# Hybrid differential and dilated attention layer with squared-ReLU MLP, two sequences

A Trainium2 kernel in Tile, and a series of changes to it. Each change is traced through the code, then its result is given.

For each of two sequences the kernel runs eight attention units, dilated and differential in turn, then an output projection, a squared-ReLU MLP and a final normalisation. Operands of the large matrix products are split into a high and a low `F32R` part, so TensorE adds two or three products per term into PSUM banks, while ScalarE, VectorE and GpSimd evacuate, exponentiate and split. `together` weaves the score stage of one unit, the value stage of the task before it and the projections of the next unit into one code order by their cost fractions. Results pass between phases through the DRAM tiles `od`, `rx`, `rd` and `yd`. Waits follow from the order in which the code accesses each tile, and slots of a tag are granted in the order of first writes.

## The inputs

The reference program's inputs, by name, type and shape:

~~~text
x_prompt: float32 [1, 1024, 1024]
x_sample: float32 [1, 1024, 1024]
g_mix: float32 [1, 1024]
w_in: float32 [1, 1024, 3072]
lam_qk: float32 [1, 4, 64]
g_diff: float32 [1, 4, 128]
g_dil: float32 [1, 512]
w_out: float32 [1, 1024, 1024]
g_mlp: float32 [1, 1024]
w_up: float32 [1, 1024, 4096]
w_down: float32 [1, 4096, 1024]
g_final: float32 [1024]
~~~

## The kernel

This version passes the check below.

~~~python
import math
from contextlib import ExitStack
import numpy as np
import concourse.bass as bass
import concourse.tile as tile
from concourse import mybir
from concourse.masks import make_identity
from concourse._compat import with_exitstack
F32 = mybir.dt.float32
F32R = mybir.dt.float32r
F16 = mybir.dt.float16
AF = mybir.ActivationFunctionType
ALU = mybir.AluOpType
P = 128
S = 1024
HS = 512
D = 1024
ND = D // P
NB = S // P
NH_A = 4
NH_B = 8
FF = 4096
FC = 256
NFC = FF // FC
EPS = 1e-5
PAUSE = 1.5
LAM_INIT = 0.8 - 0.6 * math.exp(0.0)
PATTERNS = ((128, 1), (512, 4), (2048, 16))
NC = 4
NA = S // NC
HB = P // 2
SW = S + 7 * P
NEG = -1.0e30
BIG = 3.0e38
G_MIX, G_MLP, G_FIN, G_DIFF, G_DIL = 0, 8, 16, 24, 28
@with_exitstack
def hymba_layer(ctx: ExitStack, tc: tile.TileContext, xT0, xT1, gains, lam_qk,
                w_in, w_out, w_up, w_down, strip_a, strip_b, perms, sels, out0, out1):
    nc = tc.nc
    PSUM = bass.MemoryType.PSUM
    DRAM = bass.MemoryType.DRAM
    xTs, outs = (xT0, xT1), (out0, out1)
    cp = ctx.enter_context(tc.tile_pool(name="const", bufs=1))
    dr = ctx.enter_context(tc.tile_pool(name="dram", bufs=1, space=DRAM))
    hp = ctx.enter_context(tc.tile_pool(name="h", bufs=32))
    big = ctx.enter_context(tc.tile_pool(name="big", bufs=8))
    qp = ctx.enter_context(tc.tile_pool(name="q", bufs=12))
    kp = ctx.enter_context(tc.tile_pool(name="k", bufs=4))
    wp = ctx.enter_context(tc.tile_pool(name="w", bufs=4))
    vp = ctx.enter_context(tc.tile_pool(name="v", bufs=3))
    sp = ctx.enter_context(tc.tile_pool(name="strip", bufs=1))
    wt = ctx.enter_context(tc.tile_pool(name="wt", bufs=5))
    lp = ctx.enter_context(tc.tile_pool(name="ln", bufs=2))
    st = ctx.enter_context(tc.tile_pool(name="stat", bufs=8))
    psS = ctx.enter_context(tc.tile_pool(name="psS", bufs=2, space=PSUM))
    psB = ctx.enter_context(tc.tile_pool(name="psB", bufs=4, space=PSUM))
    def bank():
        return psB.tile([P, HS], F32, name="psb", tag="psb")
    ident = cp.tile([P, P], F32, name="ident")
    make_identity(nc, ident)
    ones = cp.tile([P, P], F32, name="ones")
    nc.vector.memset(ones, 1.0)
    perm_a = cp.tile([P, P], F32, name="perm_a")
    nc.sync.dma_start(out=perm_a, in_=perms[0])
    perm_b = cp.tile([P, P], F32, name="perm_b")
    nc.sync.dma_start(out=perm_b, in_=perms[1])
    sel = cp.tile([P, 2, NC], F32, name="sel")
    nc.sync.dma_start(out=sel, in_=sels)
    sel_i, sel_c = sel[:, 0], sel[:, 1]
    eps = cp.tile([P, 1], F32, name="eps")
    nc.vector.memset(eps, EPS)
    g = cp.tile([P, 32], F32, name="g")
    nc.sync.dma_start(out=g, in_=gains)
    g_diff = cp.tile([P, NH_A], F32, name="g_diff")
    nc.vector.tensor_scalar(out=g_diff, in0=g[:, G_DIFF:G_DIFF + NH_A],
                            scalar1=1.0 - LAM_INIT, scalar2=None, op0=ALU.mult)
    lq = lp.tile([P, 4, 64], F32, name="ln", tag="ln")
    nc.sync.dma_start(out=lq, in_=lam_qk.rearrange("(o a) b -> o a b", o=1).broadcast_to((P, 4, 64)))
    lpr = lp.tile([P, 2, 64], F32, name="ln", tag="ln")
    ld = cp.tile([P, 2], F32, name="ld")
    nc.vector.tensor_mul(out=lpr[:, 0, :], in0=lq[:, 0, :], in1=lq[:, 1, :])
    nc.vector.tensor_mul(out=lpr[:, 1, :], in0=lq[:, 2, :], in1=lq[:, 3, :])
    nc.vector.reduce_sum(out=ld, in_=lpr, axis=mybir.AxisListType.X)
    le = cp.tile([P, 2], F32, name="le")
    nc.scalar.activation(out=le, in_=ld, func=AF.Exp)
    lm = cp.tile([P, 1], F32, name="lm")
    nlam = cp.tile([P, 1], F32, name="nlam")
    nc.vector.tensor_sub(out=lm, in0=le[:, 1:2], in1=le[:, 0:1])
    nc.vector.tensor_scalar(out=nlam, in0=lm, scalar1=-LAM_INIT, scalar2=None, op0=ALU.add)
    def b2f(t):
        return t.bitcast(F32)
    def split(src, hi, lo, lo_engine):
        nc.scalar.copy(out=hi, in_=src)
        lo_engine.tensor_sub(out=lo, in0=src, in1=b2f(hi))
    in_q, in_big = (qp, "q", 12), (big, "big", 8)
    def load(src, where=None):
        pool, tag, bufs = where or (wp, "raw", 2)
        t = pool.tile([P, HS], F32, name=tag, tag=tag, bufs=bufs)
        nc.sync.dma_start(out=t, in_=src)
        return t
    def wsplit(src):
        raw = load(src)
        hi = wp.tile([P, HS], F32R, name="whi", tag="whi")
        lo = wp.tile([P, HS], F32R, name="wlo", tag="wlo")
        split(raw, hi, lo, nc.gpsimd)
        return hi, lo
    def rstd(acc, n):
        ps = bank()
        nc.tensor.matmul(out=ps, lhsT=ones, rhs=acc, start=True, stop=True)
        nc.scalar.activation(out=acc, in_=ps, func=AF.Sqrt, bias=eps[:, 0:1], scale=1.0 / n)
        nc.vector.reciprocal(out=acc, in_=acc)
        return acc
    def add_square(acc, t, sq, engine=nc.gpsimd):
        nc.scalar.activation(out=sq, in_=t, func=AF.Square)
        if acc is None:
            return sq
        engine.tensor_add(out=acc, in0=acc, in1=sq)
        return acc
    def new_ln():
        return lp.tile([P, HS], F32, name="ln", tag="ln")
    def new_wt():
        return wt.tile([P, HS], F32, name="wt", tag="wt")
    def split_h(t, lo_engine=nc.gpsimd):
        hi = hp.tile([P, HS], F32R, name="h", tag="h")
        lo = hp.tile([P, HS], F32R, name="h", tag="h")
        split(t, hi, lo, lo_engine)
        return hi, lo
    def scaled(t, gcol, r, out=None):
        nc.vector.scalar_tensor_tensor(out=t if out is None else out, in0=t, scalar=gcol, in1=r, op0=ALU.mult, op1=ALU.mult)
    def mm3(ps, terms):
        n = len(terms)
        for i, (wh, wl, xh, xl) in enumerate(terms):
            nc.tensor.matmul(out=ps, lhsT=wh, rhs=xh, start=i == 0, stop=False)
            nc.tensor.matmul(out=ps, lhsT=wh, rhs=xl, start=False, stop=False)
            nc.tensor.matmul(out=ps, lhsT=wl, rhs=xh, start=False, stop=i == n - 1)
    def halves(t, hf):
        return t[:, hf * HS:(hf + 1) * HS]
    wlist, wdone = [], []
    def weight(n):
        while len(wdone) <= min(n + 1, len(wlist) - 1):
            wdone.append([wsplit(halves(wlist[len(wdone)], i)) for i in range(2)])
        return wdone[n]
    def project_steps(x, n, hf, evac):
        state = {}
        def part(d):
            if d == 0:
                state["ps"] = bank()
            w = weight(n)
            (wh, wl), (xh, xl) = w[d // 4], x[hf][d]
            e = slice(d % 4 * P, (d % 4 + 1) * P)
            for i, (l, r) in enumerate(((wh, xh), (wh, xl), (wl, xh))):
                nc.tensor.matmul(out=state["ps"], lhsT=l[:, e], rhs=r, start=d == 0 and i == 0, stop=d == ND - 1 and i == 2)
        return [(0.65, lambda d=d: part(d)) for d in range(ND)] + [(PAUSE, lambda: evac(state["ps"]))]
    yd = [dr.tile([ND, P, S], F32, name=f"yd{s}") for s in range(2)]
    rd = [dr.tile([2, P, HS], F32, name=f"rd{s}") for s in range(2)]
    rx = dr.tile([2, P, HS], F32, name="rx")
    od = [dr.tile([8, P, S], F32, name=f"od{s}") for s in range(2)]
    LO, HI = slice(0, 64), slice(64, 128)
    def q_steps(x, n, q):
        def evac(ps):
            t4 = [qp.tile([P, HS], F32R, name="q", tag="q") for _ in range(4)]
            for m, (own, oth) in enumerate(((LO, HI), (HI, LO))):
                h, l = t4[2 * m:2 * m + 2]
                nc.scalar.activation(out=h[own], in_=ps[own], func=AF.Copy, scale=-0.125)
                nc.vector.scalar_tensor_tensor(out=l[own], in0=ps[own], scalar=-0.125,
                                               in1=b2f(h)[own], op0=ALU.mult, op1=ALU.subtract)
                nc.scalar.dma_start(out=b2f(h)[oth], in_=b2f(h)[own])
                nc.sync.dma_start(out=b2f(l)[oth], in_=b2f(l)[own])
            for j in range(4):
                q[j].append(t4[j])
        return [st_ for hf in range(2) for st_ in project_steps(x, n, hf, evac)]
    def k_steps(x, n, k):
        def evac(ps, hf):
            if hf == 0:
                k.extend(kp.tile([P, S], F32R, name="k", tag="k") for _ in range(2))
            for m, (own, oth) in enumerate(((LO, HI), (HI, LO))):
                t = halves(k[m], hf)
                nc.scalar.copy(out=t[own], in_=ps[own])
                nc.vector.tensor_sub(out=t[oth], in0=ps[own], in1=b2f(t)[own])
        return [st_ for hf in range(2) for st_ in project_steps(x, n, hf, lambda ps, hf=hf: evac(ps, hf))]
    def vT_steps(x, n, vT):
        def evac(ps, hf):
            if hf == 0:
                vT.append(kp.tile([P, S], F32, name="vT", tag="k"))
            nc.scalar.copy(out=halves(vT[0], hf), in_=ps)
        return [st_ for hf in range(2) for st_ in project_steps(x, n, hf, lambda ps, hf=hf: evac(ps, hf))]
    def v_steps(srcs, v, heads):
        def four(b):
            ps = bank()
            n = len(srcs[b:b + 4])
            for j, src in enumerate(srcs[b:b + 4]):
                nc.tensor.transpose(out=ps[:, j * P:(j + 1) * P], in_=src(), identity=ident)
            pv = ps[:, :n * P].rearrange("p (j h e) -> p j h e", j=n, h=heads)
            vv = v[0].rearrange("p j (h c e) -> p j h c e", h=heads, c=2)[:, b:b + n]
            for h in range(heads):
                nc.scalar.copy(out=vv[:, :, h, 0, :], in_=pv[:, :, h, :])
                nc.vector.tensor_sub(out=vv[:, :, h, 1, :], in0=pv[:, :, h, :], in1=b2f(vv)[:, :, h, 0, :])
        def new():
            v.append(vp.tile([P, NB, 2 * P], F32R, name="v"))
        return [(0.0, new)] + [(0.5 + PAUSE, lambda b=b: four(b)) for b in range(0, len(srcs), 4)]
    def score(ps, p, bias, nm, l):
        nc.vector.tensor_tensor_reduce(out=p, in0=ps, in1=bias, op0=ALU.add, op1=ALU.min,
                                       scale=1.0, scalar=BIG, accum_out=nm)
        nc.scalar.activation(out=p, in_=p, func=AF.Exp, bias=nm, scale=-1.0, accum_out=l)
    def parts(ps, tag="wt", width=HS):
        hi = wt.tile([P, width], F32R, name=tag, tag=tag)
        lo = wt.tile([P, width], F32R, name=tag, tag=tag)
        nc.scalar.copy(out=hi, in_=ps)
        nc.vector.tensor_sub(out=lo, in0=ps, in1=b2f(hi))
        return hi, lo
    class Unit:
        pass
    def diff_steps(x, s, h):
        u = Unit()
        u.s, u.h, u.tasks = s, h, NB // 2
        u.q, u.k, u.v, vT = [[], [], [], []], [], [], []
        n = len(wlist)
        wlist.extend([w_in[8 + h], w_in[h], w_in[4 + h]])
        def strip():
            u.strip = sp.tile([P, SW], F16, name="strip_a")
            nc.sync.dma_start(out=u.strip, in_=strip_a[h])
        steps = vT_steps(x, n, vT)
        steps += v_steps([lambda j=j: vT[0][:, j * P:(j + 1) * P] for j in range(NB)], u.v, 1)
        steps += q_steps(x, n + 1, u.q) + k_steps(x, n + 2, u.k) + [(0.0, strip)]
        return u, steps
    def diff_a(u, n):
        u.w = getattr(u, "w", {})
        todo = []
        for b in range(2):
            i = 2 * n + b
            pm = []
            nm = st.tile([P, 2], F32, name="nm")
            l = st.tile([P, 2], F32, name="l")
            for m in range(2):
                yield 0.45 * b + 0.12 * m
                ps = psS.tile([P, S], F32, name="pss")
                qh, ql = (t[i // 4][:, P * (i % 4):P * (i % 4 + 1)] for t in u.q[2 * m:2 * m + 2])
                for kf in range(2):
                    kk = halves(u.k[m], kf)
                    nc.tensor.matmul(out=halves(ps, kf), lhsT=qh, rhs=kk, start=True, stop=False)
                    nc.tensor.matmul(out=halves(ps, kf), lhsT=ql, rhs=kk, start=False, stop=True)
                p = big.tile([P, S], F32, name="big", tag="big")
                o = P * (7 - i)
                score(ps, p, u.strip[:, o:o + S], nm[:, m:m + 1], l[:, m:m + 1])
                pm.append(p)
            yield 0.45 * b + 0.3
            r = st.tile([P, 2], F32, name="r")
            nc.vector.reciprocal(out=r, in_=l)
            c1 = st.tile([P, 1], F32, name="c1")
            nc.vector.tensor_mul(out=c1, in0=r[:, 1:2], in1=nlam)
            nc.gpsimd.tensor_scalar(out=pm[1], in0=pm[1], scalar1=c1[:, 0:1], scalar2=1.0,
                                    op0=ALU.mult, op1=ALU.mult)
            yield 0.45 * b + 0.42
            nc.vector.scalar_tensor_tensor(out=pm[0], in0=pm[0], scalar=r[:, 0:1], in1=pm[1],
                                           op0=ALU.mult, op1=ALU.add)
            u.w[i] = pm[0]
    def diff_b(u, n):
        ws = [u.w.pop(2 * n), u.w.pop(2 * n + 1)]
        po, v = [], u.v[0]
        def pv(kb, hi, lo):
            if kb == 0:
                po.append(bank())
            reg = po[0][:, :256]
            for j in range(2):
                h, l = (t[:, 256 * j:256 * (j + 1)] for t in (hi, lo))
                first, last = kb + j == 0, kb + j == NB - 1
                nc.tensor.matmul(out=reg, lhsT=v[:, kb + j, :P], rhs=h, start=first, stop=False)
                nc.tensor.matmul(out=reg, lhsT=v[:, kb + j, :P], rhs=l, start=False, stop=False)
                nc.tensor.matmul(out=reg, lhsT=v[:, kb + j, P:], rhs=h, start=False, stop=last)
        ready = None
        for kb in range(0, NB, 2):
            yield 0.05 + 0.1 * kb
            ps = bank()
            for j in range(4):
                nc.tensor.transpose(out=ps[:, j * P:(j + 1) * P], in_=ws[j % 2][:, (kb + j // 2) * P:(kb + j // 2 + 1) * P],
                                    identity=ident)
            t = parts(ps)
            if ready:
                yield 0.1 + 0.1 * kb
                pv(*ready)
            ready = (kb, *t)
        yield 0.85
        pv(*ready)
        yield 0.87
        o = wt.tile([P, HS], F32, name="wt", tag="wt")
        nc.scalar.copy(out=o[:, :256], in_=po[0][:, :256])
        nc.scalar.dma_start(out=od[u.s][u.h][:, 256 * n:256 * (n + 1)], in_=o[:, :256])
    def dil_steps(x, s, pr):
        u = Unit()
        u.s, u.pr, u.tasks = s, pr, 2
        u.q, u.k, u.v1, u.v2, vT = [[], [], [], []], [], [], [], []
        n = len(wlist)
        wlist.extend([w_in[20 + pr], w_in[12 + pr], w_in[16 + pr]])
        def strip():
            u.bias = sp.tile([P, 2, 640], F32, name="strip_b")
            nc.sync.dma_start(out=u.bias, in_=strip_b[:, 2 * pr:2 * pr + 2])
        steps = vT_steps(x, n, vT)
        steps += v_steps([lambda j=j: vT[0][:, P * j - HB:P * j + HB] for j in range(1, NB)], u.v1, 2)
        def ends():
            ps = bank()
            vv = u.v1[0][:, NB - 1].rearrange("p (h c e) -> p h c e", h=2, c=2)
            for j, (rows, cols) in enumerate(((LO, slice(0, P)), (HI, slice(S - P, S)))):
                nc.tensor.transpose(out=ps[:, j * P:(j + 1) * P], in_=vT[0][:, cols], identity=ident)
                pv = ps[rows, j * P:(j + 1) * P].rearrange("p (h e) -> p h e", h=2)
                nc.scalar.copy(out=vv[rows, :, 0], in_=pv)
                nc.vector.tensor_sub(out=vv[rows, :, 1], in0=pv, in1=b2f(vv)[rows, :, 0])
        steps.append((0.3 + PAUSE, ends))
        steps += v_steps([lambda j=j: vT[0][:, j % 2 * HS + j // 2:(j % 2 + 1) * HS:NC] for j in range(NB)],
                         u.v2, 2)
        steps += q_steps(x, n + 1, u.q) + k_steps(x, n + 2, u.k) + [(0.0, strip)]
        return u, steps
    def dil_a(u, m):
        k = u.k[m]
        kc = big.tile([P, S], F32R, name="kc", tag="big")
        nc.scalar.copy(out=kc.rearrange("p (c a) -> p a c", c=NC), in_=b2f(k).rearrange("p (a c) -> p a c", c=NC))
        b1, b2 = u.bias[:, m, :256], u.bias[:, m, 256:]
        s1 = st.tile([P, 2, NB], F32, name="s1", bufs=3)
        s2 = st.tile([P, 2, NB], F32, name="s2", bufs=3)
        p1, p2 = [], []
        for hf in range(2):
            ps = psS.tile([P, S], F32, name="pss")
            pt = big.tile([P, S], F32, name="big", tag="big")
            for b in range(4):
                yield (4 * hf + b) / 32
                i = 4 * hf + b
                k0, k1 = max(P * i - HB, 0), min(P * i + P + HB, S)
                reg = ps[:, 256 * b:256 * b + k1 - k0]
                for n in range(2):
                    nc.tensor.matmul(out=reg, lhsT=u.q[2 * m + n][hf][:, P * b:P * (b + 1)], rhs=k[:, k0:k1],
                                     start=n == 0, stop=n == 1)
                pv = pt[:, 256 * b:256 * b + k1 - k0]
                o = k0 - (P * i - HB)
                score(reg, pv, b1[:, o:o + k1 - k0], s1[:, 0, i:i + 1], s1[:, 1, i:i + 1])
                p1.append(pv)
        for cf in range(2):
            ps = psS.tile([P, S], F32, name="pss")
            pt = big.tile([P, S], F32, name="big", tag="big")
            for b in range(4):
                yield (8 + 4 * cf + b) / 32
                c, h2 = 2 * cf + b // 2, b % 2
                reg = ps[:, 256 * b:256 * (b + 1)]
                for n in range(2):
                    nc.tensor.matmul(out=reg, lhsT=u.q[2 * m + n][h2][:, c::NC],
                                     rhs=kc[:, NA * c:NA * (c + 1)], start=n == 0, stop=n == 1)
                pv = pt[:, 256 * b:256 * (b + 1)]
                o = P * (1 - h2)
                n = 2 * c + h2
                score(reg, pv, b2[:, o:o + 256], s2[:, 0, n:n + 1], s2[:, 1, n:n + 1])
                p2.append(pv)
        def spread(src, nv, mask):
            e = st.tile([P, nv, 2, 4, 4], F32, name=f"e{nv}", bufs=1)
            for v in range(nv):
                nc.vector.tensor_tensor(out=e[:, v], in0=src[v], in1=mask, op=ALU.mult)
            return e
        def cross(e, nv, lhsT, mask):
            ps = bank()[:, :nv * 32]
            nc.tensor.matmul(out=ps, lhsT=lhsT, rhs=e.rearrange("p v h i c -> p (v h i c)"), start=True, stop=True)
            f = st.tile([P, nv, 2, 4, 4], F32, name=f"g{nv}", bufs=1)
            pv = ps.rearrange("p (v h i c) -> p v h i c", v=nv, h=2, i=4)
            for v in range(nv):
                nc.vector.tensor_tensor(out=f[:, v], in0=pv[:, v], in1=mask, op=ALU.mult)
            return f
        shp = (P, 2, 4, 4)
        mi = sel_i.unsqueeze(1).unsqueeze(3).broadcast_to(shp)
        mc = sel_c.unsqueeze(1).unsqueeze(2).broadcast_to(shp)
        s2v = [s2[:, v].rearrange("p (c h) -> p h c", c=NC).unsqueeze(2).broadcast_to(shp) for v in range(2)]
        e = spread(s2v, 2, mi)
        yield 0.62
        f = cross(e, 2, perm_a, mc)
        uu = st.tile([P, 2, NB], F32, name="uu", bufs=2)
        nc.vector.reduce_sum(out=uu, in_=f.rearrange("p v h i c -> p v (h i) c"), axis=mybir.AxisListType.X)
        nM = st.tile([P, NB], F32, name="nM", bufs=2)
        dd = st.tile([P, 2, NB], F32, name="dd", bufs=2)
        nc.vector.tensor_tensor(out=nM, in0=s1[:, 0], in1=uu[:, 0], op=ALU.min)
        nc.vector.tensor_sub(out=dd[:, 0], in0=nM, in1=s1[:, 0])
        nc.vector.tensor_sub(out=dd[:, 1], in0=nM, in1=uu[:, 0])
        nc.scalar.activation(out=dd, in_=dd, func=AF.Exp)
        L = st.tile([P, 2, NB], F32, name="L", bufs=2)
        nc.vector.tensor_mul(out=L[:, 0], in0=dd[:, 0], in1=s1[:, 1])
        nc.vector.tensor_mul(out=L[:, 1], in0=dd[:, 1], in1=uu[:, 1])
        nc.vector.tensor_add(out=L[:, 0], in0=L[:, 0], in1=L[:, 1])
        nc.vector.reciprocal(out=L[:, 0], in_=L[:, 0])
        nc.vector.tensor_mul(out=dd[:, 0], in0=dd[:, 0], in1=L[:, 0])
        nc.vector.tensor_mul(out=dd[:, 1], in0=dd[:, 1], in1=L[:, 0])
        d1 = dd[:, 1].rearrange("p (h i) -> p h i", h=2).unsqueeze(3).broadcast_to(shp)
        e = spread([d1], 1, mc)
        for i in range(NB):
            nc.gpsimd.tensor_scalar(out=p1[i], in0=p1[i], scalar1=dd[:, 0, i:i + 1], scalar2=1.0,
                                    op0=ALU.mult, op1=ALU.mult)
        yield 0.74
        f = cross(e, 1, perm_b, mi)
        f2 = st.tile([P, NC, 2], F32, name="f2", bufs=2)
        nc.vector.reduce_sum(out=f2.rearrange("p c h -> p h c"), in_=f[:, 0].rearrange("p h i c -> p h c i"),
                             axis=mybir.AxisListType.X)
        for b in range(NB):
            nc.gpsimd.tensor_scalar(out=p2[b], in0=p2[b], scalar1=f2[:, b // 2, b % 2:b % 2 + 1], scalar2=1.0,
                                    op0=ALU.mult, op1=ALU.mult)
        u.p1, u.p2 = getattr(u, "p1", {}), getattr(u, "p2", {})
        u.p1[m], u.p2[m] = p1, p2
    def dil_b(u, m):
        p1, p2 = u.p1.pop(m), u.p2.pop(m)
        v1, v2 = u.v1[0], u.v2[0]
        def chunk(i, c):
            if i == 0:
                return p1[i][:, HB:HB + P] if c else p1[i][:, :HB]
            return p1[i][:, P * c:min(P * (c + 1), p1[i].shape[1])]
        vs = slice(m * P, (m + 1) * P)
        o = psS.tile([P, S], F32, name="pss")
        first = [True, True]
        def pv1(va, wa, b0, b1, last):
            bank = b0 // 4
            nc.tensor.matmul(out=o[:, b0 * P:b1 * P], lhsT=va, rhs=wa, start=first[bank], stop=last,
                             skip_group_check=True)
            first[bank] = False
        def band(j, hi, lo):
            for jj in ((j, j + 1) if j < 7 else (7,)):
                r = (jj - j) * 2 * P
                for w in (hi, lo):
                    va = v1[:, jj - 1, vs]
                    if jj == 4:
                        pv1(va, w[:, r:r + P], 3, 4, False)
                        pv1(va, w[:, r + P:r + 2 * P], 4, 5, False)
                    else:
                        pv1(va, w[:, r:r + 2 * P], jj - 1, jj + 1, False)
            if j == 7:
                for n, w in enumerate((hi, lo)):
                    pv1(v1[LO, 7, vs], w[LO, 2 * P:3 * P], 0, 1, n == 1)
                    pv1(v1[HI, 7, vs], w[HI, 3 * P:], 7, 8, n == 1)
        ready = None
        for j in (1, 3, 5, 7):
            yield 0.02 + 0.05 * j
            ps = bank()
            def tr(n, cols):
                nc.tensor.transpose(out=ps[:cols.shape[1], n * P:(n + 1) * P], in_=cols, identity=ident)
            tr(0, chunk(j - 1, 1)), tr(1, chunk(j, 0))
            if j < 7:
                tr(2, chunk(j, 1)), tr(3, chunk(j + 1, 0))
            else:
                tr(2, chunk(0, 0)), tr(3, p1[7][:, HB:HB + P])
            n = 4 if j < 7 else 2
            hi = wt.tile([P, HS], F32R, name="wt", tag="wt")
            lo = wt.tile([P, HS], F32R, name="wt", tag="wt")
            nc.scalar.copy(out=hi[:, :n * P], in_=ps[:, :n * P])
            nc.vector.tensor_sub(out=lo[:, :n * P], in0=ps[:, :n * P], in1=b2f(hi)[:, :n * P])
            if j == 7:
                for rows, sl in ((LO, slice(2 * P, 3 * P)), (HI, slice(3 * P, 4 * P))):
                    nc.scalar.copy(out=hi[rows, sl], in_=ps[rows, sl])
                    nc.vector.tensor_sub(out=lo[rows, sl], in0=ps[rows, sl], in1=b2f(hi)[rows, sl])
            if ready:
                yield 0.07 + 0.05 * j
                band(*ready)
            ready = (j, hi, lo)
        yield 0.47
        band(*ready)
        yield 0.5
        x = big.tile([P, S], F32, name="big", tag="big")
        for hf in range(2):
            nc.scalar.copy(out=halves(x, hf), in_=halves(o, hf))
        o2 = psS.tile([P, S], F32, name="pss")
        def classes(c, hi, lo):
            reg = o2[:, NA * c:NA * (c + 1)]
            for kc in range(2):
                va = v2[:, 2 * c + kc, vs]
                ws = slice(kc * 256, (kc + 1) * 256)
                nc.tensor.matmul(out=reg, lhsT=va, rhs=hi[:, ws], start=kc == 0, stop=False)
                nc.tensor.matmul(out=reg, lhsT=va, rhs=lo[:, ws], start=False, stop=kc == 1)
        ready = None
        for c in range(NC):
            yield 0.5 + 0.1 * c
            ps = bank()
            for kc in range(2):
                for h2 in range(2):
                    n = 2 * kc + h2
                    nc.tensor.transpose(out=ps[:, n * P:(n + 1) * P], in_=p2[2 * c + h2][:, kc * P:(kc + 1) * P],
                                        identity=ident)
            t = parts(ps)
            if ready:
                yield 0.55 + 0.1 * c
                classes(*ready)
            ready = (c, *t)
        yield 0.9
        classes(*ready)
        yield 0.95
        for hf in range(2):
            xc = x.rearrange("p (a c) -> p c a", c=NC)[:, 2 * hf:2 * hf + 2]
            nc.vector.tensor_add(out=xc, in0=halves(o2, hf).rearrange("p (c a) -> p c a", c=2), in1=xc)
        for hf in range(2):
            z = wt.tile([P, HS], F32, name="wt", tag="wt")
            nc.scalar.copy(out=z[LO], in_=halves(x, hf)[HI])
            nc.vector.tensor_add(out=halves(x, hf)[LO], in0=halves(x, hf)[LO], in1=z[LO])
        nc.sync.dma_start(out=od[u.s][4 + u.pr, 64 * m:64 * m + 64], in_=x[LO])
    def x_stat_steps(s, hf):
        r = []
        def square(d):
            t = load(halves(xTs[s][d * P:(d + 1) * P], hf), in_q)
            if d == 0:
                r.append(new_ln())
            add_square(None if d == 0 else r[0], t, r[0] if d == 0 else t)
        def finish():
            nc.sync.dma_start(out=rx[hf], in_=rstd(r[0], D))
        return [(1.0, lambda d=d: square(d)) for d in range(ND)] + [(3.0, finish)]
    def x_split_steps(s, hf, out):
        r = []
        def start():
            r.append(new_ln())
            nc.sync.dma_start(out=r[0], in_=rx[hf])
        def scale(d):
            t = load(halves(xTs[s][d * P:(d + 1) * P], hf), in_q)
            scaled(t, gain(G_MIX)[d], r[0])
            out.append(split_h(t))
        return [(0.2, start)] + [(1.2, lambda d=d: scale(d)) for d in range(ND)]
    def osrc(s, i, hf):
        return halves(od[s][i], hf)
    def head_norm_steps(s, h, hfs=(0, 1)):
        def one(hf):
            t = load(osrc(s, h, hf), in_q)
            acc = new_ln()
            nc.scalar.activation(out=acc, in_=t, func=AF.Square)
            nc.gpsimd.tensor_scalar(out=acc, in0=acc, scalar1=BIG, scalar2=1.0, op0=ALU.min, op1=ALU.mult)
            state[hf] = t, rstd(acc, P)
        def two(hf):
            t, r = state[hf]
            scaled(t, g_diff[:, h:h + 1], r)
            nc.sync.dma_start(out=osrc(s, h, hf), in_=t)
        state = {}
        return [st_ for hf in hfs for st_ in ((2.0, lambda hf=hf: one(hf)), (2.0, lambda hf=hf: two(hf)))]
    def dil_norm_steps(s):
        steps = []
        for hf in range(2):
            state = {"acc": None}
            def square(d, hf=hf, state=state):
                t = load(osrc(s, NH_A + d, hf), in_q)
                if d == 0:
                    state["acc"] = new_ln()
                add_square(None if d == 0 else state["acc"], t, state["acc"] if d == 0 else t)
            def finish(state=state):
                rstd(state["acc"], NH_B * 64)
            def scale(d, hf=hf, state=state):
                t = load(osrc(s, NH_A + d, hf), in_q)
                scaled(t, g[:, G_DIL + d:G_DIL + d + 1], state["acc"])
                nc.sync.dma_start(out=osrc(s, NH_A + d, hf), in_=t)
            steps += [(0.7, lambda d=d, f=square: f(d)) for d in range(4)] + [(2.0, finish)] + \
                     [(0.7, lambda d=d, f=scale: f(d)) for d in range(4)]
        return steps
    def mix_steps(s, hf, out, where=in_q):
        def one(i):
            out.append(split_h(load(osrc(s, i, hf), where), nc.vector if i % 2 else nc.gpsimd))
        return [(0.8, lambda i=i: one(i)) for i in range(8)]
    def out_steps(s, mix, hf):
        state = {"acc": None}
        def evac(ps, dm):
            t = load(halves(xTs[s][dm * P:(dm + 1) * P], hf), (wt, "wt", 5))
            nc.vector.tensor_add(out=t, in0=ps, in1=t)
            nc.sync.dma_start(out=halves(yd[s][dm], hf), in_=t)
            if dm == 0:
                state["acc"] = new_ln()
            add_square(None if dm == 0 else state["acc"], t, state["acc"] if dm == 0 else new_wt())
        def finish():
            nc.sync.dma_start(out=rd[s][hf], in_=rstd(state["acc"], D))
        n = len(wlist)
        wlist.extend(w_out[dm] for dm in range(ND))
        steps = []
        for dm in range(ND):
            steps += project_steps(mix, n + dm, hf, lambda ps, dm=dm: evac(ps, dm))
        return steps + [(1.5, finish)]
    def gain(g0):
        return [g[:, g0 + d:g0 + d + 1] for d in range(ND)]
    def y_tiles(s):
        if s == 0:
            ts = [big.tile([P, S], F32, name="big", tag="big") for _ in range(ND)]
            y = [[halves(t, hf) for hf in range(2)] for t in ts]
        else:
            ts = [vp.tile([P, 4, HS], F32, name="y", tag="v") for _ in range(3)]
            flat = [t[:, j] for t in ts for j in range(4)] + [qp.tile([P, HS], F32, name="q", tag="q") for _ in range(4)]
            y = [[flat[hf * ND + d] for hf in range(2)] for d in range(ND)]
        for hf in range(2):
            for d in range(ND):
                nc.sync.dma_start(out=y[d][hf], in_=halves(yd[s][d], hf))
        return y
    def mlp_norm_steps(s, hf, y, out):
        state = {}
        def start():
            state["r"] = new_ln()
            nc.sync.dma_start(out=state["r"], in_=rd[s][hf])
        def scale(d):
            t = new_wt()
            scaled(y[d][hf], gain(G_MLP)[d], state["r"], t)
            out.append(split_h(t, nc.gpsimd if d % 2 else nc.vector))
        return [(0.0, start)] + [(1.0, lambda d=d: scale(d)) for d in range(ND)]
    def mlp_steps(s, x, y):
        def chunk_steps(c):
            a = [[None, None], [None, None]]
            w, wd = [], []
            def weights():
                w.extend([[wsplit(halves(w_up[2 * c + j], i)) for i in range(2)] for j in range(2)])
            def up(hf, j):
                ps = bank()
                for d in range(ND):
                    (wh, wl), (xh, xl) = w[j][d // 4], x[hf][d]
                    e = slice(d % 4 * P, (d % 4 + 1) * P)
                    for i, (l, r) in enumerate(((wh, xh), (wh, xl), (wl, xh))):
                        nc.tensor.matmul(out=ps, lhsT=l[:, e], rhs=r, start=d + i == 0, stop=d == ND - 1 and i == 2)
                t = new_wt()
                nc.scalar.activation(out=t, in_=ps, func=AF.Relu)
                nc.vector.tensor_mul(out=t, in0=t, in1=t)
                ah = qp.tile([P, HS], F32R, name="q", tag="q")
                al = kp.tile([P, HS], F32R, name="k", tag="k")
                split(t, ah, al, nc.vector)
                a[hf][j] = (ah, al)
            def weights_down():
                rows = [slice((2 * c + j) * P, (2 * c + j + 1) * P) for j in range(2)]
                wd.extend([[wsplit(w_down[rows[j], hd * HS:(hd + 1) * HS]) for j in range(2)] for hd in range(2)])
            def down(hf, d):
                ps = bank()
                e = slice(d % 4 * P, (d % 4 + 1) * P)
                mm3(ps, [(wd[d // 4][j][0][:, e], wd[d // 4][j][1][:, e], *a[hf][j]) for j in range(2)])
                nc.vector.tensor_add(out=y[d][hf], in0=ps, in1=y[d][hf])
            order = [(hf, j) for hf in range(2) for j in range(2)]
            steps = [(0.0, weights)] + [(5.2, lambda o=o: up(*o)) for o in order]
            steps.append((0.0, weights_down))
            return steps + [(1.3, lambda hf=hf, d=d: down(hf, d)) for hf in range(2) for d in range(ND)]
        return [chunk_steps(c) for c in range(NFC)]
    def final_steps(s, hf, y):
        state = {}
        def square(d):
            t = y[d][hf]
            if d == 0:
                state["acc"] = new_ln()
            add_square(None if d == 0 else state["acc"], t, state["acc"] if d == 0 else new_wt(),
                       nc.gpsimd if d % 2 else nc.vector)
        def finish():
            rstd(state["acc"], D)
        def scale(d):
            t = y[d][hf]
            scaled(t, gain(G_FIN)[d], state["acc"])
            nc.sync.dma_start(out=halves(outs[s][d * P:(d + 1) * P], hf), in_=t)
        return [(0.5, lambda d=d: square(d)) for d in range(ND)], \
            [(3.0, finish)] + [(0.6, lambda d=d: scale(d)) for d in range(ND)]
    def run(steps):
        for _, f in steps:
            f()
    def timed(steps):
        total = sum(c for c, _ in steps) or 1.0
        t = 0.0
        for c, f in steps:
            yield t / total
            f()
            t += c
    def together(*streams):
        heap = []
        for i, g_ in enumerate(streams):
            t = next(g_, None)
            if t is not None:
                heap.append((t, i, g_))
        while heap:
            heap.sort(key=lambda e: e[:2])
            _, i, g_ = heap.pop(0)
            t = next(g_, None)
            if t is not None:
                heap.append((t, i, g_))
    def cut(steps, n):
        total, out, t = sum(c for c, _ in steps), [[] for _ in range(n)], 0.0
        for c, f in steps:
            out[min(int(n * t / (total + 1e-9)), n - 1)].append((c, f))
            t += c
        return out
    def unit_steps(x, s, i):
        return (diff_steps if i % 2 else dil_steps)(x, s, i // 2)
    def stage_a(u, n):
        return (dil_a if u.tasks == 2 else diff_a)(u, n)
    def stage_b(u, n):
        return (dil_b if u.tasks == 2 else diff_b)(u, n)
    x = [[], []]
    xt, r0 = [], [[], []]
    for d in range(ND):
        t = big.tile([P, S], F32, name="big", tag="big")
        for hf in range(2):
            nc.sync.dma_start(out=halves(t, hf), in_=halves(xTs[0][d * P:(d + 1) * P], hf))
        xt.append(t)
    def x0_stat_steps(hf):
        def square(d):
            t = halves(xt[d], hf)
            if d == 0:
                r0[hf].append(new_ln())
            add_square(None if d == 0 else r0[hf][0], t, r0[hf][0] if d == 0 else new_wt(),
                       nc.gpsimd if d % 2 else nc.vector)
        return [(0.6, lambda d=d: square(d)) for d in range(ND)] + [(3.0, lambda: rstd(r0[hf][0], D))]
    def x0_split_steps(hf):
        def scale(d):
            t = halves(xt[d], hf)
            scaled(t, gain(G_MIX)[d], r0[hf][0])
            x[hf].append(split_h(t, nc.gpsimd if d % 2 else nc.vector))
        return [(0.6, lambda d=d: scale(d)) for d in range(ND)]
    u, steps = unit_steps(x, 0, 0)
    weight(0)
    run(x0_stat_steps(0))
    run(x0_split_steps(0))
    run(x0_stat_steps(1))
    run(x0_split_steps(1))
    run(steps)
    before = None
    mix0 = [[], []]
    for n in range(16):
        s, i = n // 8, n % 8
        front = []
        if n == 5 or n == 6:
            front += x_stat_steps(1, n - 5)
        if i >= 3 and i % 2:
            front += head_norm_steps(s, i // 2 - 1)
        if n == 9:
            front += head_norm_steps(0, 3)
        if n == 10:
            front += dil_norm_steps(0)
        if n == 7:
            x = [[], []]
            nxt, steps = unit_steps(x, 1, 0)
            for hf in range(2):
                front += x_split_steps(1, hf, x[hf])
        elif n == 15:
            nxt = None
            for hf in range(2):
                front += mix_steps(0, hf, mix0[hf])
            steps = out_steps(0, mix0, 0)
        else:
            nxt, steps = unit_steps(x, (n + 1) // 8, (n + 1) % 8)
        for k, f in enumerate(cut(front + steps, u.tasks)):
            more = []
            if n == 15 and k == 2:
                more.append(timed(dil_norm_steps(1)))
            if n == 15 and k == 3:
                more.append(timed(head_norm_steps(1, 3, (0,))))
            together(*([before] if before else []), stage_a(u, k), timed(f), *more)
            before = stage_b(u, k)
        u = nxt
    mix1, x = [[], []], [[[], []], [[], []]]
    o1 = cut(out_steps(0, mix0, 1), 2)
    together(before, timed(o1[0]))
    together(timed(head_norm_steps(1, 3, (1,)) + mix_steps(1, 0, mix1[0], in_big)), timed(o1[1]))
    together(timed(out_steps(1, mix1, 0)), timed(mix_steps(1, 1, mix1[1], in_big)))
    y = [y_tiles(0), None]
    together(timed(out_steps(1, mix1, 1)), timed(mlp_norm_steps(0, 0, y[0], x[0][0])))
    m = [mlp_steps(0, x[0], y[0]), None]
    together(timed(m[0][0][:3]), timed(mlp_norm_steps(0, 1, y[0], x[0][1])))
    run(m[0][0][3:])
    for c in range(1, NFC - 1):
        run(m[0][c])
    y[1] = y_tiles(1)
    m[1] = mlp_steps(1, x[1], y[1])
    fin = [[final_steps(s, hf, y[s]) for hf in range(2)] for s in range(2)]
    last = m[0][NFC - 1]
    run(last[:3])
    together(timed(last[3:-16]), timed(mlp_norm_steps(1, 0, y[1], x[1][0])))
    together(timed(last[-16:]), timed(mlp_norm_steps(1, 1, y[1], x[1][1])))
    first = m[1][0]
    together(timed(first[:5]), timed([st_ for hf in range(2) for part in fin[0][hf] for st_ in part]))
    run(first[5:])
    for c in range(1, NFC - 1):
        run(m[1][c])
    last = m[1][NFC - 1]
    run(last[:-8])
    together(timed(last[-8:]), timed(fin[1][0][0] + fin[1][0][1]))
    run(fin[1][1][0] + fin[1][1][1])
def _biases():
    p = np.arange(P)[:, None]
    a = np.abs(p - (np.arange(SW)[None, :] - 7 * P))
    a = np.stack([2.0 ** (-8.0 * (h + 1) / NH_A) * a for h in range(NH_A)])
    def count(dist):
        n = np.zeros(dist.shape, np.int64)
        for window, dil in PATTERNS:
            n += (dist % dil == 0) & (dist <= dil * (window // (2 * dil)))
        return n
    d1 = np.abs(p - (np.arange(2 * P)[None, :] - HB))
    n1 = np.where(d1 <= HB, count(d1), 0)
    d2 = NC * np.abs(p - (np.arange(NA + P)[None, :] - P))
    n2 = np.where(d2 > HB, count(d2), 0)
    d, n = np.concatenate([d1, d2], axis=1), np.concatenate([n1, n2], axis=1)
    b = [np.where(n > 0, 2.0 ** (-8.0 * (h + 1) / NH_B) * d - np.log(np.maximum(n, 1)), -NEG) for h in range(NH_B)]
    return a.astype(np.float16), np.ascontiguousarray(np.stack(b, axis=1).astype(np.float32))
def _selections():
    p = np.arange(P)
    same = (p[:, None] % 32 == p[None, :] // NC).astype(np.float32)
    n = np.arange(4)[None, :]
    sel = np.stack([p[:, None] // 32 == n, p[:, None] % NC == n], axis=1).astype(np.float32)
    return np.stack([same, np.ascontiguousarray(same.T)]), np.ascontiguousarray(sel)
def kernel(**inputs):
    import concourse.bacc as _bacc
    from concourse.bass_utils import run_bass_kernel_spmd as _run
    a = {k: np.asarray(v) for k, v in inputs.items()}
    c = np.ascontiguousarray
    cols = lambda v: v.reshape(-1, P).T
    tiles = lambda w: c(w.reshape(ND, P, -1, P).transpose(2, 1, 0, 3)).reshape(-1, P, ND * P)
    bias_a, bias_b = _biases()
    perms, sels = _selections()
    arrays = {
        "xT0": c(a["x_prompt"][0].T),
        "xT1": c(a["x_sample"][0].T),
        "gains": c(np.concatenate([cols(a["g_mix"][0]), cols(a["g_mlp"][0]), cols(a["g_final"]),
                                   cols(a["g_diff"][0]), cols(a["g_dil"][0])], axis=1)),
        "lam_qk": c(a["lam_qk"][0]),
        "w_in": tiles(a["w_in"][0]),
        "w_out": tiles(a["w_out"][0]),
        "w_up": tiles(a["w_up"][0]),
        "w_down": c(a["w_down"][0]),
        "bias_a": bias_a,
        "bias_b": bias_b,
        "perms": perms,
        "sels": sels,
    }
    nc = _bacc.Bacc("TRN2", target_bir_lowering=False, num_devices=1)
    args = []
    for name, arr in arrays.items():
        args.append(nc.dram_tensor(name, arr.shape, mybir.dt.from_np(arr.dtype), kind="ExternalInput").ap())
    for i in range(2):
        args.append(nc.dram_tensor(f"out_{i}_dram", (D, S), F32, kind="ExternalOutput").ap())
    with tile.TileContext(nc) as tc:
        hymba_layer(tc, *args)
    r = _run(nc, [arrays], core_ids=[0])
    return tuple(c(r.results[0][f"out_{i}_dram"].T)[None] for i in range(2))
~~~

## The check

Each version is built for the chip and then run in the instruction-level simulator with its race detector on. The run must end, and the outputs must be finite and agree with the reference within bounds. A version can fail by a data race (a PSUM bank conflict among them), a semaphore race, a deadlock, NaN or inf, wrong values, a read of memory that it has not written, or a refusal by the build. The simulator fills memory that was never written with NaN and refuses most reads of bytes that still belong to an earlier tile. Tile gives a tile its slot at its first write; tiles of one tag take their slots in the order in which the code first writes them, while other ready work may be reordered; a deadlock over slots is found when the kernel is built.

## Change 1, to the kernel above

~~~diff
--- before.py
+++ after.py
@@ -92,7 +92,7 @@
     def split(src, hi, lo, lo_engine):
         nc.scalar.copy(out=hi, in_=src)
         lo_engine.tensor_sub(out=lo, in0=src, in1=b2f(hi))
-    in_q, in_big = (qp, "q", 12), (big, "big", 8)
+    in_g, in_q, in_big = (wp, "g", 8), (qp, "q", 12), (big, "big", 8)
     def load(src, where=None):
         pool, tag, bufs = where or (wp, "raw", 2)
         t = pool.tile([P, HS], F32, name=tag, tag=tag, bufs=bufs)
@@ -100,8 +100,8 @@
         return t
     def wsplit(src):
         raw = load(src)
-        hi = wp.tile([P, HS], F32R, name="whi", tag="whi")
-        lo = wp.tile([P, HS], F32R, name="wlo", tag="wlo")
+        hi = wp.tile([P, HS], F32R, name="whi", tag="g", bufs=8)
+        lo = wp.tile([P, HS], F32R, name="wlo", tag="g", bufs=8)
         split(raw, hi, lo, nc.gpsimd)
         return hi, lo
     def rstd(acc, n):
@@ -136,17 +136,17 @@
     def halves(t, hf):
         return t[:, hf * HS:(hf + 1) * HS]
     wlist, wdone = [], []
-    def weight(n):
-        while len(wdone) <= min(n + 1, len(wlist) - 1):
-            wdone.append([wsplit(halves(wlist[len(wdone)], i)) for i in range(2)])
-        return wdone[n]
-    def project_steps(x, n, hf, evac):
+    def weights_to(n):
+        while len(wdone) < min(n, 2 * len(wlist)):
+            i = len(wdone)
+            wdone.append(wsplit(halves(wlist[i // 2], i % 2)))
+    def project_steps(x, n, hf, evac, last):
         state = {}
         def part(d):
             if d == 0:
                 state["ps"] = bank()
-            w = weight(n)
-            (wh, wl), (xh, xl) = w[d // 4], x[hf][d]
+            weights_to(2 * n + (4 if last and d > 4 else 3))
+            (wh, wl), (xh, xl) = wdone[2 * n + d // 4], x[hf][d]
             e = slice(d % 4 * P, (d % 4 + 1) * P)
             for i, (l, r) in enumerate(((wh, xh), (wh, xl), (wl, xh))):
                 nc.tensor.matmul(out=state["ps"], lhsT=l[:, e], rhs=r, start=d == 0 and i == 0, stop=d == ND - 1 and i == 2)
@@ -168,7 +168,7 @@
                 nc.sync.dma_start(out=b2f(l)[oth], in_=b2f(l)[own])
             for j in range(4):
                 q[j].append(t4[j])
-        return [st_ for hf in range(2) for st_ in project_steps(x, n, hf, evac)]
+        return [st_ for hf in range(2) for st_ in project_steps(x, n, hf, evac, hf == 1)]
     def k_steps(x, n, k):
         def evac(ps, hf):
             if hf == 0:
@@ -177,13 +177,13 @@
                 t = halves(k[m], hf)
                 nc.scalar.copy(out=t[own], in_=ps[own])
                 nc.vector.tensor_sub(out=t[oth], in0=ps[own], in1=b2f(t)[own])
-        return [st_ for hf in range(2) for st_ in project_steps(x, n, hf, lambda ps, hf=hf: evac(ps, hf))]
+        return [st_ for hf in range(2) for st_ in project_steps(x, n, hf, lambda ps, hf=hf: evac(ps, hf), hf == 1)]
     def vT_steps(x, n, vT):
         def evac(ps, hf):
             if hf == 0:
                 vT.append(kp.tile([P, S], F32, name="vT", tag="k"))
             nc.scalar.copy(out=halves(vT[0], hf), in_=ps)
-        return [st_ for hf in range(2) for st_ in project_steps(x, n, hf, lambda ps, hf=hf: evac(ps, hf))]
+        return [st_ for hf in range(2) for st_ in project_steps(x, n, hf, lambda ps, hf=hf: evac(ps, hf), hf == 1)]
     def v_steps(srcs, v, heads):
         def four(b):
             ps = bank()
@@ -492,7 +492,7 @@
     def x_stat_steps(s, hf):
         r = []
         def square(d):
-            t = load(halves(xTs[s][d * P:(d + 1) * P], hf), in_q)
+            t = load(halves(xTs[s][d * P:(d + 1) * P], hf), in_g)
             if d == 0:
                 r.append(new_ln())
             add_square(None if d == 0 else r[0], t, r[0] if d == 0 else t)
@@ -513,7 +513,7 @@
         return halves(od[s][i], hf)
     def head_norm_steps(s, h, hfs=(0, 1)):
         def one(hf):
-            t = load(osrc(s, h, hf), in_q)
+            t = load(osrc(s, h, hf), in_g)
             acc = new_ln()
             nc.scalar.activation(out=acc, in_=t, func=AF.Square)
             nc.gpsimd.tensor_scalar(out=acc, in0=acc, scalar1=BIG, scalar2=1.0, op0=ALU.min, op1=ALU.mult)
@@ -529,14 +529,14 @@
         for hf in range(2):
             state = {"acc": None}
             def square(d, hf=hf, state=state):
-                t = load(osrc(s, NH_A + d, hf), in_q)
+                t = load(osrc(s, NH_A + d, hf), in_g)
                 if d == 0:
                     state["acc"] = new_ln()
                 add_square(None if d == 0 else state["acc"], t, state["acc"] if d == 0 else t)
             def finish(state=state):
                 rstd(state["acc"], NH_B * 64)
             def scale(d, hf=hf, state=state):
-                t = load(osrc(s, NH_A + d, hf), in_q)
+                t = load(osrc(s, NH_A + d, hf), in_g)
                 scaled(t, g[:, G_DIL + d:G_DIL + d + 1], state["acc"])
                 nc.sync.dma_start(out=osrc(s, NH_A + d, hf), in_=t)
             steps += [(0.7, lambda d=d, f=square: f(d)) for d in range(4)] + [(2.0, finish)] + \
@@ -561,7 +561,7 @@
         wlist.extend(w_out[dm] for dm in range(ND))
         steps = []
         for dm in range(ND):
-            steps += project_steps(mix, n + dm, hf, lambda ps, dm=dm: evac(ps, dm))
+            steps += project_steps(mix, n + dm, hf, lambda ps, dm=dm: evac(ps, dm), True)
         return steps + [(1.5, finish)]
     def gain(g0):
         return [g[:, g0 + d:g0 + d + 1] for d in range(ND)]
@@ -692,7 +692,7 @@
             x[hf].append(split_h(t, nc.gpsimd if d % 2 else nc.vector))
         return [(0.6, lambda d=d: scale(d)) for d in range(ND)]
     u, steps = unit_steps(x, 0, 0)
-    weight(0)
+    weights_to(2)
     run(x0_stat_steps(0))
     run(x0_split_steps(0))
     run(x0_stat_steps(1))
~~~

The change puts the weight halves into one eight-slot tag "g" shared with the normalisation loads, and replaces weight with weights_to, which prefetches by half matrix. Two things are to be checked: whether every first write in tag "g" gets a slot whose release does not depend on that write, and whether weights_to has split each half before project_steps reads it from wdone.

`wsplit` gives each half matrix a `hi` and a `lo` tile, so eight slots hold four halves. At matrix n the target 2n+3 keeps halves 2n, 2n+1 and 2n+2: six slots. Half 2n+3 comes only with `last and d > 4`, when `part(3)` has issued the last matmuls on half 2n, so six stay live. The normalisation loads never overlap each other; `head_norm_steps` frees its tile in `two` before the next `one`. That makes seven. In the MLP, `weights` takes all eight; the four `up` steps precede `weights_down`, and all `down` steps precede the next `weights`. Every releasing access stands earlier in the code and needs no later "g" tile.

`part` reads `wdone[2 * n + d // 4]`, at most index 2n+1, after a call asking for at least 2n+3 entries. The cap `2 * len(wlist)` is at least 2n+2, because matrix n enters `wlist` when its steps are built. Entry i is `halves(wlist[i // 2], i % 2)`, the half that `d // 4` selects. Both places hold.

Verdict: it passes the check.

Result: the version passed the check.

## Change 2, to the kernel above

~~~diff
--- before.py
+++ after.py
@@ -523,7 +523,7 @@
             scaled(t, g_diff[:, h:h + 1], r)
             nc.sync.dma_start(out=osrc(s, h, hf), in_=t)
         state = {}
-        return [st_ for hf in hfs for st_ in ((2.0, lambda hf=hf: one(hf)), (2.0, lambda hf=hf: two(hf)))]
+        return [st_ for hf in range(2) for st_ in ((2.0, lambda hf=hf: one(hf)), (2.0, lambda hf=hf: two(hf)))]
     def dil_norm_steps(s):
         steps = []
         for hf in range(2):
~~~

The change makes head_norm_steps build its steps for both column halves on every call, whatever hfs it is given. Two things are to be checked: whether each column half of od[1][3] is normalised exactly once before mix_steps reads it, and whether diff_b has stored all columns of od[1][3] that the call made at n == 15 and k == 3 loads.

`head_norm_steps(1, 3, (0,))` at n = 15, `k` = 3 and `head_norm_steps(1, 3, (1,))` after the loop now each build `one` and `two` for both halves. Each half of `od[1][3]` is therefore loaded, scaled and stored twice before the last `mix_steps` reads it. With gains that differ between rows that is wrong by value, but the first call meets another fault earlier.

`diff_b` for task n stores columns 256n to 256n+255 after `yield 0.87`. At `k` = 3, `before` is task 2, so columns 512 to 767 are stored at 0.87 of this `together`. Task 3, with columns 768 to 1023, runs only in `together(before, timed(o1[0]))`.

The first call's four steps cost 2.0 each, so `one(1)` is issued at 0.5. It loads columns 512 to 1023 while neither store stands before it in the code. Order follows the code, so the stores wait for the load and not the reverse. All 128 × 512 elements come from DRAM never written, which the simulator fills with NaN.

Verdict: it produces NaN or inf.

Result: the version produced NaN or inf.

~~~text
NonfiniteError: od1_134 has 65536 nan elements, 100%
~~~

## Change 3, to the kernel above

~~~diff
--- before.py
+++ after.py
@@ -702,15 +702,15 @@
     mix0 = [[], []]
     for n in range(16):
         s, i = n // 8, n % 8
-        front = []
+        front, side = [], []
         if n == 5 or n == 6:
-            front += x_stat_steps(1, n - 5)
+            side += x_stat_steps(1, n - 5)
         if i >= 3 and i % 2:
-            front += head_norm_steps(s, i // 2 - 1)
+            side += head_norm_steps(s, i // 2 - 1)
         if n == 9:
-            front += head_norm_steps(0, 3)
+            side += head_norm_steps(0, 3)
         if n == 10:
-            front += dil_norm_steps(0)
+            side += dil_norm_steps(0)
         if n == 7:
             x = [[], []]
             nxt, steps = unit_steps(x, 1, 0)
@@ -723,13 +723,13 @@
             steps = out_steps(0, mix0, 0)
         else:
             nxt, steps = unit_steps(x, (n + 1) // 8, (n + 1) % 8)
+        side = cut(side, u.tasks)
         for k, f in enumerate(cut(front + steps, u.tasks)):
-            more = []
             if n == 15 and k == 2:
-                more.append(timed(dil_norm_steps(1)))
+                side[k] += dil_norm_steps(1)
             if n == 15 and k == 3:
-                more.append(timed(head_norm_steps(1, 3, (0,))))
-            together(*([before] if before else []), stage_a(u, k), timed(f), *more)
+                side[k] += head_norm_steps(1, 3, (0,))
+            together(*([before] if before else []), stage_a(u, k), timed(f), timed(side[k]))
             before = stage_b(u, k)
         u = nxt
     mix1, x = [[], []], [[[], []], [[], []]]
~~~

The change moves the statistics and normalisation steps from front into side, a separate stream cut over the tasks and woven in by together. Two things are to be checked: whether the twelve "q" slots can be granted in code order with the side loads among the next unit's q_steps tiles, and whether the two "ln" slots cover all accumulators alive at once.

At odd n `u` holds eight "q" tiles, and `diff_a` last reads the four of half 0 in task 1. With an empty `front` the next unit's steps cost 50.0, so its `evac` calls at 28.4 and 35.1 fall in `k` = 2: 4 + 8 = 12. `head_norm_steps` alone is cut so that `two(1)` opens `k` = 2, before the first `evac`. At n = 5 the side cost is 19, and `one(1)` opens `k` = 3 with twelve slots held. Its load waits for `diff_a`'s last score matmuls, which read tiles already written and need nothing from it; no later "q" write of that pass queues behind it. At n = 7 the `evac` calls fall in `k` = 2 and 3, and at n = 15 there are none; the loads of `front` come before, one at a time beside at most nine tiles. At n = 6 and 10 the loads of `k` = 1 stand before the second `evac` at 0.31, or from 0.59 on, after `dil_a`'s last q read at 15/32.

Within `side` each accumulator's last reader precedes the next `new_ln()`. Beside it lives one `r` of `x_split_steps` at n = 7 or one `state["acc"]` of `out_steps` at n = 15. That is two of two.

Verdict: it passes the check.

Result: the version passed the check.

## Change 4, on top of change 1

~~~diff
--- before.py
+++ after.py
@@ -702,15 +702,15 @@
     mix0 = [[], []]
     for n in range(16):
         s, i = n // 8, n % 8
-        front = []
+        front, side = [], []
         if n == 5 or n == 6:
-            front += x_stat_steps(1, n - 5)
+            side += x_stat_steps(1, n - 5)
         if i >= 3 and i % 2:
-            front += head_norm_steps(s, i // 2 - 1)
+            side += head_norm_steps(s, i // 2 - 1)
         if n == 9:
-            front += head_norm_steps(0, 3)
+            side += head_norm_steps(0, 3)
         if n == 10:
-            front += dil_norm_steps(0)
+            side += dil_norm_steps(0)
         if n == 7:
             x = [[], []]
             nxt, steps = unit_steps(x, 1, 0)
@@ -723,13 +723,13 @@
             steps = out_steps(0, mix0, 0)
         else:
             nxt, steps = unit_steps(x, (n + 1) // 8, (n + 1) % 8)
+        side = cut(side, u.tasks)
         for k, f in enumerate(cut(front + steps, u.tasks)):
-            more = []
             if n == 15 and k == 2:
-                more.append(timed(dil_norm_steps(1)))
+                side[k] += dil_norm_steps(1)
             if n == 15 and k == 3:
-                more.append(timed(head_norm_steps(1, 3, (0,))))
-            together(*([before] if before else []), stage_a(u, k), timed(f), *more)
+                side[k] += head_norm_steps(1, 3, (0,))
+            together(*([before] if before else []), stage_a(u, k), timed(f), timed(side[k]))
             before = stage_b(u, k)
         u = nxt
     mix1, x = [[], []], [[[], []], [[], []]]
~~~

The change moves the statistics and normalisation steps from front into side, a separate stream cut over the tasks and woven in by together. Two things are to be checked: whether tag "g" has a slot for each side load beside the weight halves that weights_to keeps live, and whether the "ln" accumulators of side, x_split_steps and out_steps fit in two slots.

Each weight half takes two "g" slots. `weights_to` keeps halves 2n to 2n+2, and half 2n+3 is split only when `last and d > 4`, after the final matmuls on half 2n; weights hold six of eight. `side` is one sequence per n. `x_stat_steps` and `dil_norm_steps` finish with a tile inside one step. `head_norm_steps` keeps `t` from `one` to `two`: alone, it is cut into `one(0)` and `two(0)`, then `one(1)`, then `two(1)`, so a tile can stay held into the next task. At n = 15 `side[k] += dil_norm_steps(1)` stands behind `two(1)`. Six plus one is seven, and each release precedes the next load in the code.

Inside `side` one accumulator lives at a time. At n = 5 `finish` falls in `k` = 1 and `one(0)` in `k` = 2. At n = 7 `x_split_steps` adds one `r`, and half 0's last reader precedes half 1's `start`. At n = 15 `out_steps` adds one `state["acc"]` from `k` = 1 on. No case needs more than two slots, and `lp` has `bufs=2`.

Verdict: it passes the check.

Result: the version passed the check.

## Change 5, on top of change 4

~~~diff
--- before.py
+++ after.py
@@ -813,6 +813,7 @@
     for i in range(2):
         args.append(nc.dram_tensor(f"out_{i}_dram", (D, S), F32, kind="ExternalOutput").ap())
     with tile.TileContext(nc) as tc:
-        hymba_layer(tc, *args)
+        with tc.manual_schedule():
+            hymba_layer(tc, *args)
     r = _run(nc, [arrays], core_ids=[0])
     return tuple(c(r.results[0][f"out_{i}_dram"].T)[None] for i in range(2))
~~~

The change wraps the call of hymba_layer in tc.manual_schedule(), so that instructions keep the order in which the code issues them. Two things are to be checked: whether in that order each tile's first write comes after the last access of the tile whose slot it takes, and whether accesses to shared tiles and to od, rx, rd and yd still get their waits.

At n = 2, `k` = 0, three "v" tiles are held of `bufs=3`: `v1` and `v2` of the current dilated unit, read later by `dil_b`, and the previous differential unit's tile, read by `before`, its last `diff_b`. That stream calls `pv` at 0.3, 0.5, 0.7 and 0.85. The next unit's share costs 22.6, so `four(0)` is issued at 13.4 / 22.6 = 0.59 and `four(4)` at 0.68.

`nc.scalar.copy` in `four(0)` makes the first write of a fourth tile and waits for the `pv` calls at 0.7 and 0.85. The call at 0.7 stands on TensorE behind the transposes of `four(4)`, which need a bank. All four are held: `po`; `four(0)`'s own; the one of `cross` at 0.62, whose VectorE reader is behind `four(0)`'s `tensor_sub`; and `diff_b`'s at 0.65, whose ScalarE reader is behind the stuck copy. The call at 0.85 needs that same reader. The circle is closed.

The DRAM tiles are not involved: `od`, `rx`, `rd` and `yd` have their stores before their loads in this order.

Verdict: it deadlocks.

Result: the version deadlocked.

~~~text
DeadlockException: Deadlock detected!
Tile v_2151 (needed by I-2157, InstTensorCopy from kernel.py::196) is waiting for a slot of tag 'v' (without tag= or offset=, a tile's tag is its name) of pool 'v' (bufs=3); all of that tag's slots are held by v_1437, v_1520, v_720.
Tile psb_2198 (needed by I-2199, InstMatmult from kernel.py::192) is waiting for a slot of tag 'psb' (without tag= or offset=, a tile's tag is its name) of pool 'psB' (bufs=4); all of that tag's slots are held by psb_2072, psb_2152, psb_2159, psb_2189.
If the tiles on a line above must be live at the same time, raise bufs= for their tag or give some of them another tag.
  line 815, in kernel: with tile.TileContext(nc) as tc:
~~~

## Change 6, to the kernel above

~~~diff
--- before.py
+++ after.py
@@ -733,9 +733,7 @@
             before = stage_b(u, k)
         u = nxt
     mix1, x = [[], []], [[[], []], [[], []]]
-    o1 = cut(out_steps(0, mix0, 1), 2)
-    together(before, timed(o1[0]))
-    together(timed(head_norm_steps(1, 3, (1,)) + mix_steps(1, 0, mix1[0], in_big)), timed(o1[1]))
+    together(before, timed(mix_steps(1, 0, mix1[0], in_big) + head_norm_steps(1, 3, (1,))), timed(out_steps(0, mix0, 1)))
     together(timed(out_steps(1, mix1, 0)), timed(mix_steps(1, 1, mix1[1], in_big)))
     y = [y_tiles(0), None]
     together(timed(out_steps(1, mix1, 1)), timed(mlp_norm_steps(0, 0, y[0], x[0][0])))
~~~

The change merges two together calls into one, running the last diff_b, the whole of out_steps(0, mix0, 1), and mix_steps followed by head_norm_steps side by side. Two things are to be checked: whether all of od[1] half 0 is normalised before mix_steps loads it, and whether the last diff_b store into od[1][3] precedes the load of half 1 in head_norm_steps.

`mix_steps(1, 0, mix1[0], in_big)` loads half 0 of `od[1][0]` to `od[1][7]`. Heads 0 to 2 were normalised at n = 11, 13 and 15, and the four dilated rows by `dil_norm_steps(1)` at n = 15, `k` = 2. Half 0 of `od[1][3]` comes from `diff_b` tasks 0 and 1 and was normalised at `k` = 3. All of this stands in earlier `together` calls, so the first place holds.

Half 1 of `od[1][3]` is columns 512 to 1023, from tasks 2 and 3. Task 2 stored its columns at n = 15, `k` = 3. Task 3 is `before` in the merged call and stores columns 768 to 1023 after `yield 0.87`.

The second stream costs 8 × 0.8 + 2 × 2.0 = 10.4, so `one(1)` loads at 6.4 / 10.4 = 0.62. `together` issues the smaller time first, so the load precedes that store in the code, and the store is ordered behind it. Nothing else has written those columns: 128 × 256 elements, half the loaded tile, are NaN.

Verdict: it produces NaN or inf.

Result: the version produced NaN or inf.

~~~text
NonfiniteError: od1_134 has 32768 nan elements, 50%
~~~
